# A change to a kernel

A Trainium2 kernel in Tile. Each change is traced through the code before it is run; then its result is given, and at the end why.

## The inputs

From the reference program:

~~~python
D_MODEL = 1024
BATCH = 1
SEQ = 512
DEPTH = 2
GRID_W = 64
CTX_LEN = 256
N_MIXERS = 3
N_HEADS = 16
N_KV_HEADS = 4
HEAD_DIM = 64
Q_PER_KV = N_HEADS // N_KV_HEADS
WINDOW = 128
ATTN_BLOCK = 128
ATTN_SCALE = HEAD_DIM ** -0.5
ROPE_BASE = 10000.0
ROPE_FREQS = HEAD_DIM // 4
CHUNK = 128
GMLP_WIDTH = D_MODEL
GMLP_GROUPS = 8
GMLP_GROUP_DIM = GMLP_WIDTH // GMLP_GROUPS
CONV_WIDTH = 3
N_EXPERTS = 16
N_EXPERT_GROUPS = 4
EXPERTS_PER_GROUP = N_EXPERTS // N_EXPERT_GROUPS
TOP_K = 2
D_EXPERT = 512
MOE_BLOCK = 128
ALPHA = (2 * DEPTH) ** 0.25
BETA = (8 * DEPTH) ** -0.25
LN_EPS = 1e-5
kernel_name = "hybrid_dit_interleaved_moe"
_drawn_inputs = setup_inputs
def setup_inputs(seed: int = 0) -> dict:
    key = jax.random.key(seed)
    keys = jax.random.split(key, 32)
    kgen = (keys[i] for i in range(32))
    D = D_MODEL
    def nrm(shape, scale):
        return jax.random.normal(next(kgen), shape, jnp.float32) * scale
    n_a = len(range(0, DEPTH, N_MIXERS))
    n_b = len(range(1, DEPTH, N_MIXERS))
    n_c = len(range(2, DEPTH, N_MIXERS))
    qkv_width = (N_HEADS + 2 * N_KV_HEADS) * HEAD_DIM
    return {
        "x": nrm((BATCH, SEQ, D), 1.0),
        "c": nrm((BATCH, D), 1.0),
        "ctx": nrm((BATCH, CTX_LEN, D), 1.0),
        "c_ctx": nrm((D,), 1.0),
        "w_mod": nrm((DEPTH, D, 6 * D), 0.5 * D ** -0.5),
        "b_mod": nrm((DEPTH, 6 * D), 0.02),
        "ln1_g": 1.0 + nrm((DEPTH, D), 0.02),
        "ln1_b": nrm((DEPTH, D), 0.02),
        "ln2_g": 1.0 + nrm((DEPTH, D), 0.02),
        "ln2_b": nrm((DEPTH, D), 0.02),
        "router_w": nrm((D, N_EXPERTS), D ** -0.5),
        "router_bias": nrm((N_EXPERTS,), 0.01),
        "moe_w1": nrm((DEPTH, N_EXPERTS, D, D_EXPERT), D ** -0.5),
        "moe_w3": nrm((DEPTH, N_EXPERTS, D, D_EXPERT), D ** -0.5),
        "moe_w2": nrm((DEPTH, N_EXPERTS, D_EXPERT, D), BETA * D_EXPERT ** -0.5),
        "a_w_qkv": nrm((n_a, D, qkv_width), D ** -0.5),
        "a_w_o": nrm((n_a, N_HEADS * HEAD_DIM, D), BETA * (N_HEADS * HEAD_DIM) ** -0.5),
        "a_sink": nrm((n_a, N_HEADS), 0.5),
        "b_w_in": nrm((n_b, D, 2 * GMLP_WIDTH), D ** -0.5),
        "b_b_in": nrm((n_b, 2 * GMLP_WIDTH), 0.02),
        "b_ln_g": 1.0 + nrm((n_b, GMLP_WIDTH), 0.02),
        "b_ln_b": nrm((n_b, GMLP_WIDTH), 0.02),
        "b_w_s": nrm((n_b, GMLP_GROUPS, CHUNK, CHUNK), 0.5 * CHUNK ** -0.5),
        "b_b_s": 1.0 + nrm((n_b, CHUNK, GMLP_GROUPS), 0.02),
        "b_w_out": nrm((n_b, GMLP_WIDTH, D), BETA * GMLP_WIDTH ** -0.5),
        "c_w_in": nrm((n_c, D, 3 * D), D ** -0.5),
        "c_w_conv": nrm((n_c, CONV_WIDTH, D), CONV_WIDTH ** -0.5),
        "c_w_out": nrm((n_c, D, D), BETA * D ** -0.5),
    }
def setup_inputs(seed=0):
    import zlib
    import numpy as np
    out = dict(_drawn_inputs(seed))
    spreads = {}
    factors = {'ctx': 5.907,
     'b_mod': 3.123,
     'a_sink': 64.0,
     'b_b_in': 8.0,
     'b_ln_g': 64.0,
     'b_ln_b': 64.0,
     'b_b_s': 38.935,
     'router_bias': 2.708}
    for name, (base, spread) in spreads.items():
        noise = np.random.default_rng([zlib.crc32(name.encode()), seed]).standard_normal(out[name].shape)
        drawn = base * np.exp(spread * noise) if base else spread * noise
        out[name] = jnp.asarray(drawn.astype(out[name].dtype))
    for name, factor in factors.items():
        out[name] = (out[name] * factor).astype(out[name].dtype)
    return out
~~~

## The kernel

This version passes the check below. Parts that the changes do not touch are left out, as marked.

~~~python
import math
from contextlib import ExitStack, contextmanager
import concourse.bass as bass
import concourse.tile as tile
from concourse import mybir
from concourse._compat import with_exitstack
F32 = mybir.dt.float32
F32R = mybir.dt.float32r
BF = mybir.dt.bfloat16
I32 = mybir.dt.int32
AF = mybir.ActivationFunctionType
OP = mybir.AluOpType
AX = mybir.AxisListType
ALPHA = 4.0 ** 0.25
EPS = 1e-5
D = 1024
T = 512
NT = 4
E = 16
NEG = -1.0e30
OOB = 16384.0
NS, NP, NU = 28, 12, 8
LOOK = 25
VIS = ([(-1, 128), (-1, 128), (0, 128), (1, 128), (6, 64), (7, 64), (2, 128), (3, 128), (8, 64), (9, 64), (4, 128),
        (5, 128), (10, 64), (11, 64), (12, 64), (13, 64)],
       [(-1, 128), (-1, 128), (4, 64), (5, 64), (0, 320), (6, 64), (1, 256), (7, 64), (8, 64), (2, 192), (9, 64),
        (3, 128), (10, 64), (11, 64), (12, 64), (13, 64)])
NOV = 10
NR = E - 2
def units_of(l):
    r, row = [], NOV * 128
    for v, (_, cap) in enumerate(VIS[l]):
        for o in range(0, cap, 128):
            r.append((v, o, min(128, cap - o), row))
            row += r[-1][2]
    return r, row
UNITS = [units_of(l)[0] for l in range(2)]
ZR = [units_of(l)[1] - 128 for l in range(2)]
C_ID, C_COS, C_SIN, C_T16, C_PAIR, C_MISC, C_CAP, C_KEEP = 0, 128, 384, 640, 896, 912, 944, 1072
C_MP, C_MN, C_IOTA, C_TRI, C_SEL, C_SELX, C_END = 1072, 1200, 1328, 1456, 1584, 1712, 1840
def make_consts():
    import numpy as np
    a = np.zeros((128, C_END), np.float32)
    i = np.arange(128)
    a[:, C_ID:C_ID + 128] = np.eye(128)
    a[:, C_MP:C_MP + 128] = np.where(i[None, :] < i[:, None], NEG, 0.0)
    a[:, C_MN:C_MN + 128] = np.where(i[None, :] > i[:, None], NEG, 0.0)
    tok = np.arange(T)
    fr = np.power(np.float32(10000.0), -np.arange(16, dtype=np.float32) / np.float32(16))
    ar = (tok // 64).astype(np.float32)[:, None] * fr[None, :]
    ac = (tok % 64).astype(np.float32)[:, None] * fr[None, :]
    ang = np.concatenate([ar, ar, ac, ac], -1).astype(np.float32)
    cos, sin = np.cos(ang), np.sin(ang)
    sgn = np.tile(np.concatenate([-np.ones(16), np.ones(16)]), 2)[None, :]
    a[:, C_COS:C_COS + 256] = cos.reshape(4, 128, 64).transpose(1, 0, 2).reshape(128, 256)
    a[:, C_SIN:C_SIN + 256] = (sin * sgn).reshape(4, 128, 64).transpose(1, 0, 2).reshape(128, 256)
    a[:, C_IOTA:C_IOTA + 128] = i[None, :]
    a[:, C_TRI:C_TRI + 128] = (i[:, None] < i[None, :])
    a[:, C_SEL:C_SEL + 128] = (i % 32 == 0)[:, None]
    a[:, C_SELX:C_SELX + 128] = (i % 32 == 16)[:, None]
    o = np.arange(16)
    a[:, C_T16:C_T16 + 256] = (o[None, :] <= o[:, None]).astype(np.float32).reshape(1, 256)
    j = np.arange(4)
    a[:, C_PAIR:C_PAIR + 16] = (j[None, :] < j[:, None]).astype(np.float32).reshape(1, 16)
    a[:, C_MISC] = i
    a[:, C_MISC + 1:C_MISC + 5] = j[None, :]
# ... lines 67 to 79 left out
def hybrid_kernel(ctx: ExitStack, tc: tile.TileContext, A, out):
    nc = tc.nc
    V, SC, PE, GP, SP = nc.vector, nc.scalar, nc.tensor, nc.gpsimd, nc.sync
    cst = ctx.enter_context(tc.tile_pool(name="cst", bufs=1))
    S = ctx.enter_context(tc.tile_pool(name="s", bufs=NS))
    XP = ctx.enter_context(tc.tile_pool(name="xp", bufs=6))
    sm = ctx.enter_context(tc.tile_pool(name="sm", bufs=1))
    ps = ctx.enter_context(tc.tile_pool(name="ps", bufs=2, space=bass.MemoryType.PSUM))
    dr = ctx.enter_context(tc.tile_pool(name="dr", bufs=1, space=bass.MemoryType.DRAM))
    pass
    uid = [0]
    def nid():
        uid[0] += 1
        return uid[0]
    def slot(shape, dt=F32, nm="s"):
        return S.tile(shape, dt, name=f"{nm}{nid()}", tag="s")
    def xslot(shape, dt=F32, nm="x"):
        return XP.tile(shape, dt, name=f"{nm}{nid()}", tag="x")
    def pslot():
        return PP[0].tile([128, 640], F32, name=f"P{nid()}", tag="P")
    def hslot(shape, dt=F32, nm="h"):
        return PP[0].tile(shape, dt, name=f"{nm}{nid()}", tag="h")
    def uslot(shape, dt=F32, nm="u"):
        return PP[0].tile(shape, dt, name=f"{nm}{nid()}", tag="u")
    def psA():
        return ps.tile([128, 1024], F32, name=f"pa{nid()}", tag="A", bufs=2)
    def psB():
        return ps.tile([128, 512], F32, name=f"pb{nid()}", tag="B", bufs=2)
    def psT(dt=F32):
        return ps.tile([128, 512], dt, name=f"pt{nid()}", tag="T", bufs=2)
    def small(shape, dt=F32, nm="m", bufs=2):
        return sm.tile(shape, dt, name=f"{nm}_{nid()}", tag=nm, bufs=bufs)
    def tt2(shape, dt=F32, nm="t"):
        return sm.tile(shape, dt, name=f"{nm}_{nid()}", tag="t2", bufs=9)
# ... lines 114 to 118 left out
    for j in range(48):
        pieces += [("mt", 1, j)]
        if 20 <= j < 20 + 2 * NOV and j % 2:
            pieces += [("zero", (j - 20) // 2)]
    pieces += [("wo", j) for j in range(8)]
    def moe_pieces(l):
        r, us = [], UNITS[l]
        def use(v, js):
            r.extend(p for p in [("moe", l, v, j) for j in js] if p not in r)
        for i, (v, o, n, row) in enumerate(us):
            use(v, range(8))
            if i:
                use(us[i - 1][0], range(8, 12))
            if i == 1:
                use(v, range(8, 12))
        use(us[-1][0], range(8, 12))
        return r
# ... lines 136 to 140 left out
    KSPLIT = ("qkv", "wo", "winv", "winu", "wout")
    raws, pairs, wdma = {}, {}, [None]
    issued, nsplit = [0], [0]
    LS, LR = [4], [8]
    limit = [pos["moe", 0, 2, 0]]
    regs = {}
    def issue(n):
        while issued[0] < min(n, limit[0]):
# ... lines 149 to 154 left out
            if p[0] == "zero":
                with tc.issue_after(wdma[0].ins):
                    SP.dma_start(ydr[p[1] * 128:(p[1] + 1) * 128, :].rearrange("p (a b) -> p a b", b=128),
                                 zero[:, None, :].to_broadcast([128, D // 128, 128]))
# ... lines 159 to 166 left out
            issued[0] += 1
    why = "an expert's number, and a count of blocks that the number of tokens bounds"
    def fetch(l, r, j, t):
        if (l, r) not in regs:
            regs[l, r] = nc.values_load(RT[l]["int"][0:1, r:r + 1], engines=[mybir.EngineType.SP], min_val=0,
                                        max_val=E - 1, skip_runtime_bounds_check_because=why)
        SP.dma_start(t, A["moe"][l, bass.ds(regs[l, r], 1), j].rearrange("a p n -> (a p) n"))
    def split(src):
        hi = slot([128, 1024], F32R, "wh")
        lo = slot([128, 1024], F32R, "wl")
        SC.copy(hi, src)
        V.tensor_sub(lo, src, hi.bitcast(F32))
        return hi, lo
    def ensure_split(n):
        while nsplit[0] < min(n, limit[0]):
            p = pieces[nsplit[0]]
            if p[0] not in KSPLIT:
                if p[0] == "zero":
                    issue(nsplit[0] + 1)
                elif nsplit[0] not in used:
                    return
            else:
                issue(nsplit[0] + 1)
                pairs[p] = split(raws[p])
            nsplit[0] += 1
    used = set()
    def raw(*p):
        i = pos[p]
        used.add(i)
        issue(i + 1)
        return raws[p]
    def hl(*p):
        ensure_split(pos[p] + 1)
        return pairs[p]
    def adv(*p):
        i = pos[p]
        issue(i + 1 + LR[0])
        ensure_split(i + 1 + LS[0])
        issue(i + 1 + LS[0] + LR[0])
    zero = cst.tile([128, 128], F32, name="zero")
    GP.memset(zero, 0.0)
    cols = cst.tile([128, 328], F32, name="cols")
    SP.dma_start(cols, A["cols"])
# ... lines 210 to 217 left out
    cc = cst.tile([128, C_KEEP], F32, name="cc")
    SP.dma_start(cc, A["consts"][:, :C_KEEP])
    issue(10)
    sinkv = cst.tile([128, 16], F32, name="sinkv")
    SP.dma_start(sinkv, A["sink"].to_broadcast([128, 16]))
    rb = cst.tile([128, 16], F32, name="rb")
    SP.dma_start(rb, A["rbias"].to_broadcast([128, 16]))
    onesf = cst.tile([128, 128], F32, name="onesf")
    GP.memset(onesf, 1.0)
    idf = cc[:, C_ID:C_ID + 128]
    cs = cst.tile([128, 8, 32], F32, name="cs")
    SC.activation(cs[:, :, 0:16], cvec[:, 0:8, None].to_broadcast([128, 8, 16]), AF.Silu)
    SC.activation(cs[:, :, 16:32], cvec[:, 8:16, None].to_broadcast([128, 8, 16]), AF.Silu)
    sel2 = cst.tile([128, 2], F32R, name="sel2")
    V.tensor_copy(sel2[:, 0:1], ct[:, C_SEL - C_KEEP:C_SEL - C_KEEP + 1])
    V.tensor_copy(sel2[:, 1:2], ct[:, C_SELX - C_KEEP:C_SELX - C_KEEP + 1])
    idr = cst.tile([128, 128], F32R, name="idr")
    V.tensor_copy(idr, idf)
    idb = cst.tile([128, 128], BF, name="idb")
    V.tensor_copy(idb, idf)
    mk = cst.tile([128, 2, 128], BF, name="mk")
    V.tensor_copy(mk.rearrange("p a b -> p (a b)"), ct[:, C_MP - C_KEEP:C_MP - C_KEEP + 256])
    iotab = cst.tile([128, 128], BF, name="iotab")
    V.tensor_copy(iotab, ct[:, C_IOTA - C_KEEP:C_IOTA - C_KEEP + 128])
    trib = cst.tile([128, 128], BF, name="trib")
    V.tensor_copy(trib, ct[:, C_TRI - C_KEEP:C_TRI - C_KEEP + 128])
    onesb = cst.tile([128, 128], BF, name="onesb")
    V.memset(onesb, 1.0)
    selr = cst.tile([128, 128], F32R, name="selr")
    V.tensor_copy(selr, ct[:, C_SEL - C_KEEP:C_SEL - C_KEEP + 128])
    nsink = cst.tile([128, 16], F32, name="nsink")
    V.tensor_scalar(nsink, sinkv, -1.0, None, op0=OP.mult)
    aux = cst.tile([128, 4, 4], BF, name="aux")
    GP.memset(aux, 0.0)
    V.tensor_copy(aux[:, :, 0], cc[:, C_MISC:C_MISC + 1].to_broadcast([128, 4]))
    V.tensor_copy(aux[:, :, 1], cc[:, C_MISC + 1:C_MISC + 5])
    GP.memset(aux[:, :, 2], 1.0)
    mdr = dr.tile([8, D], F32, name="mdr")
    hdr = dr.tile([T, D], F32, name="hdr")
    ydr = dr.tile([max(ZR) + 1, D], F32, name="ydr")
    for z in ZR:
        SP.dma_start(ydr[z:z + 1, :].rearrange("o (a b) -> (o a) b", b=128), zero[0:8, :])
    mcol = cst.tile([128, 16, 2], F32, name="mcol")
    mv = [cst.tile([128, 48], F32, name=f"mv{l}") for l in range(2)]
# ... lines 262 to 290 left out
    def gemt(l, j):
# ... lines 292 to 294 left out
        else:
            GP.tensor_mul(w, w, srow[0])
            SC.activation(w, w, AF.Identity, accum_out=mv[l][:, j:j + 1])
        adv("mt", l, j)
# ... lines 299 to 311 left out
    def load_row(ap, nm="row", alloc=slot, q=SC):
        t = alloc([128, D], F32, nm)
        q.dma_start(t, ap.to_broadcast([128, D]))
        return t
# ... lines 316 to 322 left out
    def hsplit(src, hi, lo, k, col, n):
        g, b = mcol[:, 8 + k, col:col + 1], mcol[:, k, col:col + 1]
        tmp = tt2([128, 512], F32, "ht")[:, :n]
        V.tensor_scalar(tmp, src, g, b, op0=OP.mult, op1=OP.add)
        SC.activation(hi, src, AF.Identity, bias=b, scale=g)
        V.tensor_sub(lo, tmp, hi.bitcast(F32))
    cT, hT = {}, {}
    att = ExitStack()
    PP = [att.enter_context(tc.tile_pool(name="ph", bufs=8))]
# ... lines 332 to 347 left out
    def proj(p, h, i, w, c):
        r = slice(i * 128, (i + 1) * 128)
        for j in range(4):
            wh, wl = hl(w, 4 * c + j)
            for kk in range(2):
                k = 2 * j + kk
                hh, hlo = h[k]
                o = slice(kk * 512, kk * 512 + 512)
                PE.matmul(p, hh[:, r], wh[:, o], start=(k == 0), stop=False)
                PE.matmul(p, hh[:, r], wl[:, o], start=False, stop=False)
                PE.matmul(p, hlo[:, r], wh[:, o], start=False, stop=(k == 7))
    def rope(p, t, nh):
        n = nh * 64
        t1 = tt2([128, 512], F32, "rp1")[:, :n]
        t2 = tt2([128, 512], F32, "rp2")[:, :n]
# ... lines 363 to 379 left out
    def flush():
        while todo:
            todo.pop(0)()
# ... lines 383 to 396 left out
        V.tensor_tensor(kl, kv_, kh.bitcast(F32), op=OP.subtract)
        def tail():
            for s, src in ((0, kh), (1, kl)):
                pt = psT(F32R)
                for g in range(4):
                    PE.transpose(pt[:, g * 128:(g + 1) * 128], src[:, g].rearrange("p a d -> p (a d)"), idr)
                pv = pt.bitcast(F32).rearrange("p (g n) -> p g n", g=4)
                cp = SC.copy if s == 0 else V.tensor_copy
                if i < 4:
                    for b in range(2):
                        cp(kT[s][b][:, :, i * 128:(i + 1) * 128], pv[:, 2 * b:2 * b + 2])
                else:
                    cp(kTc[s][:, :, (i - 4) * 128:(i - 3) * 128], pv)
# ... lines 410 to 414 left out
    def gem(n):
        for _ in range(n):
            if nmod[0] < 96:
                gemt(nmod[0] // 48, nmod[0] % 48)
                nmod[0] += 1
# ... lines 420 to 431 left out
        def tail():
            for s in range(2):
                pt = psT(F32R)
                for h in range(4):
                    PE.transpose(pt[:, h * 128:(h + 1) * 128], qbs[s][:, h].rearrange("p a d -> p (a d)"), idr)
                (SC.copy if s == 0 else V.tensor_copy)(qT[c, t][:, s * 4:s * 4 + 4, :],
                                                       pt.bitcast(F32).rearrange("p (g n) -> p g n", g=4))
# ... lines 439 to 445 left out
    OT = {}
    LR[0] = 6
    def att_unit(t, p, prev):
# ... lines 449 to 452 left out
        P = {}
# ... lines 454 to 482 left out
    def att_pv(t, p, P, kbs, es):
        po = psB()
        dg = [tt2([128, 4, 128], F32, "dg") for _ in range(2)]
        for a in range(2):
            GP.tensor_tensor(dg[a], idf[:, None, :].to_broadcast([128, 4, 128]),
                             es[:, a * 4:a * 4 + 4, None].to_broadcast([128, 4, 128]), op=OP.mult)
        nb = len(kbs)
        late = []
        for i, kb in enumerate(kbs):
# ... lines 492 to 499 left out
            def mm(i=i, kb=kb, tl=tl):
                for a in range(2):
                    g = 2 * p + a
                    PE.matmul(po[a * 64:(a + 1) * 64, :], Vt[kb // 3][:, kb % 3, g * 64:(g + 1) * 64], tl[:, a, :],
                              start=(i == 0), stop=(i == nb - 1), skip_group_check=True)
            if late:
                late.pop()()
# ... lines 507 to 520 left out
    PP[0] = att.enter_context(tc.tile_pool(name="pp", bufs=NP))
# ... lines 522 to 531 left out
    PP[0] = ctx.enter_context(tc.tile_pool(name="pu", bufs=NU))
    def ln_stats(z, w):
        st = small([128, 2, 6], F32, w + "st")
        for i in range(2):
            V.bn_stats(st[:, i, :], z[:, i * 512:(i + 1) * 512])
        return ln_rstd(st, w)
    def ln_rstd(st, w):
        mv = small([128, 2], F32, w + "mv")
        V.bn_aggr(mv, st)
        v = small([128, 3], F32, w + "nv")
        V.tensor_scalar(v[:, 0:1], mv[:, 1:2], EPS, None, op0=OP.add)
        y = newton([v[:, i:i + 1] for i in range(3)], w)
        nmr = small([128, 1], F32, w + "nm")
        V.scalar_tensor_tensor(nmr, mv[:, 0:1], -1.0, y, op0=OP.mult, op1=OP.mult)
        return y, nmr
    @contextmanager
    def in_order(*engines):
        traced = nc.cur_bb.bb.instructions
        n = len(traced)
        yield
        before = {}
        for i in traced[n:]:
            for e in engines:
                if i.engine == e.engine:
                    if e in before:
                        tc.add_manual_dep(i, before[e].name, mybir.DependencyInfo(
                            mybir.DependencyClass.NoSync, mybir.DependencyReason.DATA), reason="order")
                    before[e] = i
    def last_norm(l, X, py, gf):
        R = RT[l]
# ... lines 562 to 568 left out
        def rows(t, u, y):
            for n in range(2):
                PE.matmul(o[t][n], R["oT"][n * 64:n * 64 + 64, u, t * 128:(t + 1) * 128], y[n * 64:n * 64 + 64, :],
                          start=(u == 0), stop=(u == 1))
        for t in range(4):
            rows(t, 0, R["yp"])
        def add(t, n):
            ns = slice(n * 512, n * 512 + 512)
            V.scalar_tensor_tensor(X[t][:, ns], o[t][n], 1.0, X[t][:, ns], op0=OP.mult, op1=OP.add,
                                   accum_out=s[:, t, n:n + 1])
        def mean(t):
            V.tensor_scalar(nmu[:, t:t + 1], s[:, t, 0:1], s[:, t, 1:2], -1.0 / D, op0=OP.add, op1=OP.mult)
            for n in range(2):
                j = tt2([128, 512], F32, "sq")
                SC.activation(j, X[t][:, n * 512:n * 512 + 512], AF.Square, bias=nmu[:, t:t + 1],
                              accum_out=q[:, t, n:n + 1])
        def var(t):
            w = v[t // 2][:, 0, t % 2:t % 2 + 1]
            V.tensor_scalar(w, q[:, t, 0:1], q[:, t, 1:2], 1.0 / D, op0=OP.add, op1=OP.mult)
            V.tensor_scalar(w, w, EPS, None, op0=OP.add)
        def norm(i):
            var(2 * i)
            var(2 * i + 1)
            y = newton([v[i][:, k] for k in range(3)], "x", 2)
            nmr = small([128, 2], F32, "xm")
            V.tensor_mul(nmr, nmu[:, 2 * i:2 * i + 2], y)
            return y, nmr
        with in_order(PE, V, SC):
            V.scalar_tensor_tensor(ys, py, R["gs"][:, 1:2], gf, op0=OP.mult, op1=OP.mult)
            for t in range(4):
                rows(t, 1, ys)
# ... lines 600 to 608 left out
        V.tensor_scalar(yi, v[0].bitcast(I32), 1, None, op0=OP.arith_shift_right)
        V.tensor_scalar(v[1], v[0], 0.25, None, op0=OP.mult)
        V.tensor_scalar(yi, yi, -1, 0x5F3759DF, op0=OP.mult, op1=OP.add)
        V.tensor_scalar(v[2], v[0], 0.0625, None, op0=OP.mult)
# ... lines 613 to 622 left out
    RT = {}
    NG = [ZR[l] // 128 + 1 - NOV for l in range(2)]
    def ln1_rows(l):
        ga = load_row(mdr[l * 4:l * 4 + 1, :], alloc=uslot)
        G = load_row(mdr[l * 4 + 2:l * 4 + 3, :], alloc=uslot)
        B = load_row(mdr[l * 4 + 1:l * 4 + 2, :], alloc=uslot)
        g1 = load_row(A["ln1_g"][l:l + 1, :], alloc=uslot)
        b1 = load_row(A["ln1_b"][l:l + 1, :], alloc=uslot)
        t = uslot([128, D], F32, "row")
        GP.tensor_mul(t, G, b1)
        GP.tensor_add(B, B, t)
        V.tensor_mul(G, G, g1)
        SC.mul(g1, g1, ALPHA)
        SC.mul(b1, b1, ALPHA)
        gc = small([128, 8], F32, "gc", 1)
        bc = small([128, 8], F32, "bc", 1)
# ... lines 639 to 649 left out
        R = {}
# ... lines 651 to 654 left out
        V.tensor_copy(R["be"], q[:, 0:16])
# ... lines 656 to 659 left out
        RT[l] = R
        return ga, g1, b1, G, B
    def out_half(l, name, n, lh, x, ga, t, lg):
        p = psA()[:, 0:512]
# ... lines 664 to 675 left out
        def logits():
            pt = psT()
            for k in range(4):
                PE.transpose(pt[:, k * 128:(k + 1) * 128], x[:, n * 512 + k * 128:n * 512 + (k + 1) * 128], idf)
            zt = tt2([128, 512], F32, "zt")
            SC.copy(zt, pt)
            for k in range(4):
                PE.matmul(lg[:, t * 16:(t + 1) * 16], zt[:, k * 128:(k + 1) * 128], RT[l]["rwg"][:, n * 4 + k, :],
                          start=(t + n + k == 0), stop=(n + k == 4), skip_group_check=True)
        return logits
    def route(l, s):
        R = RT[l]
# ... lines 688 to 691 left out
        def order(v, n, r, a, b):
            vj = v[:, :, None, :].to_broadcast([128, n, 4, 4])
            vi = v[:, :, :, None].to_broadcast([128, n, 4, 4])
            V.tensor_tensor(a, vj, vi, op=OP.is_equal)
            V.tensor_tensor(a, a, pair[:, None, :, :].to_broadcast([128, n, 4, 4]), op=OP.mult)
            V.tensor_tensor(b, vj, vi, op=OP.is_gt)
            V.tensor_add(a, a, b)
            V.tensor_reduce(r, a, axis=AX.X, op=OP.add)
# ... lines 700 to 702 left out
        V.scalar_tensor_tensor(w2, rank, 1.5, ss, op0=OP.is_lt, op1=OP.mult)
# ... lines 704 to 715 left out
            for a in range(t):
                PE.matmul(o, onesb, R["sel"][:, a, :], start=False, stop=(a == t - 1), skip_group_check=True)
        key = R["key"].rearrange("p t e -> p (t e)")
        V.scalar_tensor_tensor(key, pp, 1.0, R["sel"].rearrange("p t e -> p (t e)"), op0=OP.add, op1=OP.mult)
        V.tensor_scalar(key, key, -1.0, None, op0=OP.add)
    def plan(l):
        R = RT[l]
        iota = cc[:, C_MISC + 8:C_MISC + 8 + NR]
        pp = psB()[:, :16]
        for t in range(4):
            PE.matmul(pp, onesb, R["sel"][:, t, :], start=(t == 0), stop=(t == 3))
        cu = small([128, NR], F32, "pcu", 1)
        V.scalar_tensor_tensor(cu, pp[:, 2:], 16.0, iota, op0=OP.mult, op1=OP.subtract)
        a = tt2([128, NR, NR], F32, "pa")
        V.tensor_tensor(a, cu[:, None, :].to_broadcast([128, NR, NR]), cu[:, :, None].to_broadcast([128, NR, NR]),
                        op=OP.is_gt)
        rk = small([128, NR], F32, "prk", 1)
        V.tensor_reduce(rk, a, axis=AX.X, op=OP.add)
        pm = R["pm"] = small([128, NR, NR], F32, "ppm", 1)
        V.tensor_tensor(pm, rk[:, None, :].to_broadcast([128, NR, NR]), iota[:, :, None].to_broadcast([128, NR, NR]),
                        op=OP.is_equal)
        q = tt2([128, NR, NR], F32, "pq")
        V.tensor_tensor(q, pm, cc[:, None, C_MISC + 10:C_MISC + 10 + NR].to_broadcast([128, NR, NR]), op=OP.mult)
        eb = small([128, NR], F32, "peb", 1)
        V.tensor_reduce(eb, q, axis=AX.X, op=OP.add)
        R["int"] = small([128, NR + 1], I32, "pint", 1)
        V.tensor_copy(R["int"][:, 0:NR], eb)
        con = cc[:, C_CAP + 64 * l:C_CAP + 64 * l + 32].rearrange("p (a e) -> p a e", a=2)
        cb = R["cb"] = small([128, 2, 16], F32, "pcb", 1)
        V.tensor_copy(cb[:, :, 0:2], con[:, :, 0:2])
        q = tt2([128, 2, NR, NR], F32, "pq")
        V.tensor_tensor(q, pm.rearrange("p r e -> p e r")[:, None].to_broadcast([128, 2, NR, NR]),
                        con[:, :, None, 2:].to_broadcast([128, 2, NR, NR]), op=OP.mult)
        V.tensor_reduce(cb[:, :, 2:], q, axis=AX.X, op=OP.add)
        ov = small([128, 16], F32, "pov", 1)
        V.tensor_tensor(ov, pp, cb[:, 0, :], op=OP.subtract)
        nb = R["nb"] = small([128, 16], F32, "pnb", 1)
        V.tensor_scalar(nb, ov, 0.5, None, op0=OP.is_gt)
        for lim in (128.5, 256.5):
            V.scalar_tensor_tensor(nb, ov, lim, nb, op0=OP.is_gt, op1=OP.add)
        no = small([128, 1], F32, "pno", 1)
        V.tensor_reduce(no, nb, axis=AX.X, op=OP.add)
        V.tensor_copy(R["int"][:, NR:], no)
        R["n"] = nc.values_load(R["int"][0:1, NR:], min_val=0, max_val=NOV, skip_runtime_bounds_check_because=why)
        def places():
            kr = R["kr"] = small([128, 4, 16], F32, "pkr", 1)
            V.tensor_copy(kr[:, :, 0:2], R["key"][:, :, 0:2])
            for i in range(2):
                ts = slice(2 * i, 2 * i + 2)
                q = tt2([128, 2, NR, NR], F32, "pq")
                V.tensor_tensor(q, R["key"][:, ts, None, 2:].to_broadcast([128, 2, NR, NR]),
                                pm[:, None].to_broadcast([128, 2, NR, NR]), op=OP.mult)
                V.tensor_reduce(kr[:, ts, 2:], q, axis=AX.X, op=OP.add)
        def rows():
            def al(x):
                return x[:, None, :].to_broadcast([128, 4, 16])
            cum = R["cum"] = small([128, 16], F32, "pcm", 1)
            q = tt2([128, 16, 16], F32, "pq")
            V.tensor_tensor(q, cc[:, C_T16:C_T16 + 256].rearrange("p (a b) -> p a b", a=16),
                            nb[:, None, :].to_broadcast([128, 16, 16]), op=OP.mult)
            V.tensor_reduce(cum, q, axis=AX.X, op=OP.add)
            dl = small([128, 16], F32, "pdl", 1)
            V.tensor_sub(dl, cum, nb)
            V.scalar_tensor_tensor(dl, dl, 128.0, cb[:, 0, :], op0=OP.mult, op1=OP.subtract)
            V.tensor_sub(dl, dl, cb[:, 1, :])
            m = small([128, 4, 16], F32, "pm", 1)
            V.tensor_tensor(m, R["key"], al(cb[:, 0, :]), op=OP.is_ge)
            V.tensor_tensor(m, m, al(dl), op=OP.mult)
            Q = small([128, 4, 16], F32, "pQ", 1)
            V.tensor_tensor(Q, R["key"], al(cb[:, 1, :]), op=OP.add)
            V.tensor_add(Q, Q, m)
            V.scalar_tensor_tensor(Q, Q, 4096.0, R["sel"], op0=OP.add, op1=OP.mult)
            ab = small([128, 2, 4], F32, "pab", 1)
            V.tensor_reduce(ab[:, 0, :], Q, axis=AX.X, op=OP.max)
            V.tensor_reduce(ab[:, 1, :], Q, axis=AX.X, op=OP.add)
            V.tensor_sub(ab[:, 1, :], ab[:, 1, :], ab[:, 0, :])
            is_a = R["isa"] = small([128, 4, 16], F32, "pia", 1)
            V.tensor_tensor(is_a, Q, ab[:, 0, :, None].to_broadcast([128, 4, 16]), op=OP.is_equal)
            V.tensor_scalar(ab, ab, -4096.0, None, op0=OP.add)
            mv_ = small([128, 2, 4], F32, "pmv", 1)
            V.tensor_scalar(mv_, ab, ZR[l] - 0.5, None, op0=OP.is_lt)
            V.scalar_tensor_tensor(mv_, ab, -float(ZR[l]), mv_, op0=OP.add, op1=OP.mult)
            R["row"] = small([128, 2, 4], I32, "prow", 1)
            V.tensor_scalar(R["row"], mv_, float(ZR[l]), None, op0=OP.add)
        def gates():
            s, g, is_a = R["s"], R["gw"], R["isa"]
            den = small([128, 4], F32, "rdn", 1)
# ... lines 803 to 812 left out
            for u in range(2):
                q = tt2([128, 4, NR], F32, "pq")
                r = VIS[l][u - 2][0]
                V.tensor_tensor(q, g[:, :, 2:], pm[:, None, r, :].to_broadcast([128, 4, NR]), op=OP.mult)
                V.tensor_reduce(R["gl"][:, u, :], q, axis=AX.X, op=OP.add)
        return places, rows, gates
    def tokens(gi, hot, n):
        p = psB()
        for i in range(n):
            for t in range(4):
                oh = small([128, 128], BF, "oh", 6)
                hot(oh, i, t)
                PE.matmul(p[:, i * 4:i * 4 + 4], oh, aux[:, t, :], start=(i == 0 and t == 0), stop=(t == 3),
                          skip_group_check=True)
        r = small([128, NOV, 4], F32, "sr")[:, :n]
        V.tensor_copy(r.rearrange("p a b -> p (a b)"), p[:, :n * 4])
        ix = small([128, NOV], F32, "six")[:, :n]
        iv = small([128, NOV], F32, "siv")[:, :n]
        V.scalar_tensor_tensor(ix, r[:, :, 1], 128.0, r[:, :, 0], op0=OP.mult, op1=OP.add)
        V.tensor_scalar(iv, r[:, :, 2], -OOB, OOB, op0=OP.mult, op1=OP.add)
        V.tensor_add(gi, ix, iv)
    def slots(l, g0, g1):
        R = RT[l]
        def hot(oh, i, t):
            for v, o, n, row in UNITS[l]:
                c = row - (NOV + g0 + i) * 128
                if 0 <= c < 128:
                    k = R["key"][:, t, v:v + 1] if v < 2 else R["kr"][:, t, VIS[l][v][0] + 2:VIS[l][v][0] + 3]
                    V.tensor_scalar(oh[:, c:c + n], iotab[:, :n], k, -float(o), op0=OP.subtract, op1=OP.is_equal)
        tokens(R["gi"][:, g0:g1], hot, g1 - g0)
    last = [None]
    def gather(gi, xg=None):
        if xg is None:
            xg = uslot([128, D], F32, "xg")
        GP.memset(xg, 0.0)
        last[0] = GP.indirect_dma_start(out=xg, out_offset=None, in_=hdr,
                                        in_offset=bass.IndirectOffsetOnAxis(ap=gi, axis=0),
                                        bounds_check=T - 1, oob_is_err=False)
        return xg
    def to_xT(xg, xt=None):
        xt = xt or uslot([128, 8, 128], F32, "xt")
        for a in range(2):
            pt = psT()
            for k in range(4):
                c = (a * 4 + k) * 128
                PE.transpose(pt[:, k * 128:(k + 1) * 128], xg[:, c:c + 128], idf)
            (SC.copy if a else V.tensor_copy)(xt[:, a * 4:a * 4 + 4, :], pt.rearrange("p (k n) -> p k n", k=4))
        return xt
    def gemm1(n, xt, c, get, adv):
        p = psA() if n == 128 else psB()
        for k in range(8):
            w = get(k)
            for h in range(2):
                o = p[:, h * 512:h * 512 + 512] if n == 128 else p[h * 64:h * 64 + 64, :]
                PE.matmul(o.rearrange("p (m c) -> p m c", m=2), xt[:, k, c:c + n],
                          w.rearrange("p (m h c) -> p h m c", m=2, h=2)[:, h], start=(k == 0), stop=(k == 7),
                          skip_group_check=True)
            adv()
        return p
    def glu(n, p):
        m = n // 64
        s = tt2([128, m, 256], F32, "si")
        pv = p.rearrange("p (h c) -> p h c", h=m)
        SC.activation(s, pv[:, :, :256], AF.Silu)
        V.tensor_mul(s, s, pv[:, :, 256:])
        return s
    def to_hT(n, s):
        pt = psT()
        m = n // 32
        sv = s.rearrange("p h c -> p (h c)")
        for k in range(m):
            PE.transpose(pt[:, k * 128:(k + 1) * 128], sv[:, k * 128:(k + 1) * 128], idf)
        hh = tt2([128, m * 128], F32, "hh")
        SC.copy(hh, pt[:, :m * 128])
        if n == 128:
            return [hh[:, f * 128:(f + 1) * 128] for f in range(4)]
        return [hh[:, f % 2 * 128 + f // 2 * 64:f % 2 * 128 + f // 2 * 64 + 64] for f in range(4)]
    def gemm2(n, ht, get, adv):
        py = psA() if n == 128 else psB()
        for f in range(4):
            w = get(8 + f)
            for h in range(2):
                o = py[:, h * 512:h * 512 + 512] if n == 128 else py[h * 64:h * 64 + 64, :]
                PE.matmul(o, ht[f], w[:, h * 512:h * 512 + 512], start=(f == 0), stop=(f == 3), skip_group_check=True)
            adv()
        return py
    def store(n, row, py, gf, ys=None):
        ys = ys or uslot([128, n * 8], F32, "ys")
        V.tensor_mul(ys, py, gf[n])
        if n == 128:
            GP.dma_start(ydr[row:row + 128, :], ys)
        else:
            for h in range(2):
                GP.dma_start(ydr[row:row + 64, h * 512:h * 512 + 512], ys[h * 64:h * 64 + 64, :])
    def last_slots(l):
        R = RT[l]
        R["oT"] = slot([128, 2, 512], F32, "oT")
        R["gs"] = small([128, 2], F32, "gs", 1)
        q = psB()
        for u in range(2):
            pt = psT()
            k = VIS[l][u - 2][0] + 2
            for t in range(4):
                oh = small([128, 2, 64], F32, "ohf", 2)
                V.tensor_scalar(oh, iotab[:, None, 0:64].to_broadcast([128, 2, 64]), R["kr"][:, t, k:k + 1], None,
                                op0=OP.is_equal)
                oh = oh.rearrange("p a b -> p (a b)")
                PE.transpose(pt[:, t * 128:(t + 1) * 128], oh, idf)
                PE.matmul(q[:, u:u + 1], oh, R["gl"][:, u, t:t + 1], start=(u + t == 0), stop=(t == 3),
                          skip_group_check=True)
            SC.copy(R["oT"][:, u, :], pt)
        V.tensor_copy(R["gs"], q[:, 0:2])
    def collect(l, a, alloc):
        R = RT[l]
        for t in range(4):
            R["y", t, a] = alloc([128, D], F32, "y")
            GP.indirect_dma_start(out=R["y", t, a], out_offset=None, in_=ydr[:ZR[l] + 1, :],
                                  in_offset=bass.IndirectOffsetOnAxis(ap=R["row"][:, a, t:t + 1], axis=0),
                                  bounds_check=ZR[l], oob_is_err=False)
    def combine(l, a, X):
        R = RT[l]
        for t in range(4):
            V.scalar_tensor_tensor(X[t], R["y", t, a], R["g"][:, a, t:t + 1], X[t], op0=OP.mult, op1=OP.add)
    def moe(l, rest, X):
        R = RT[l]
        gfr = mdr[l * 4 + 3:l * 4 + 4, :]
        gf = {128: load_row(gfr, alloc=xslot), 64: xslot([128, 512], F32, "gfh")}
        for h in range(2):
            SC.dma_start(gf[64][h * 64:h * 64 + 64, :], gfr[:, h * 512:h * 512 + 512].to_broadcast([64, 512]))
        xg = {}
        for g in range(2):
            slots(l, g, g + 1)
            xg[g] = gather(R["gi"][:, g:g + 1])
        places, rows, gates = plan(l)
        with tc.issue_after(last[0].ins):
            rest(0, 2)
        more(l, gf)
        first = pos["moe", l, 0, 0]
        limit[0] = len(pieces) if l else pos["winu", 0]
        done = [0]
        units = UNITS[l]
        n = len(units)
        xt = {0: to_xT(xg[0])}
        pend = None
        def stage(i):
            v = units[i][0]
            lastuse = i + 1 == n or units[i + 1][0] != v
            def adv():
                if lastuse:
                    done[0] += 1
                    issue(first + done[0] + LOOK)
            return lambda j: raw("moe", l, v, j), adv
        def fin():
            i, ht = pend
            py = gemm2(units[i][2], ht, *stage(i))
            if i < n - 2:
                store(units[i][2], units[i][3], py, gf)
            elif i == n - 2:
                R["yp"] = slot([128, 512], F32, "ys")
                V.scalar_tensor_tensor(R["yp"], py, R["gs"][:, 0:1], gf[64], op0=OP.mult, op1=OP.mult)
            return py
        for i, (v, o, m, row) in enumerate(units):
            g, c = row // 128 - NOV, row % 128
            p = gemm1(m, xt[g], c, *stage(i))
            s = glu(m, p)
            if i == 0:
                places()
                slots(l, 2, 4)
                rows()
            if c == 0 and g + 2 < NG[l]:
                xg[g + 2] = gather(R["gi"][:, g + 2:g + 3])
                if i == 0:
                    with tc.issue_after(last[0].ins):
                        rest(2, 4)
            if c + m == 128 and g + 1 < NG[l]:
                xt[g + 1] = to_xT(xg[g + 1])
                if i and g + 3 < NG[l]:
                    slots(l, g + 3, g + 4)
            if i == n // 2:
                gates()
            if i == n - 4:
                last_slots(l)
            if pend:
                fin()
            if i == n - 2:
                collect(l, 1, uslot)
                collect(l, 0, slot)
            if i == n - 1:
                combine(l, 1, X)
            pend = (i, to_hT(m, s))
        py = fin()
        combine(l, 0, X)
        limit[0] = len(pieces) if l else pos["moe", 1, 2, 0]
        return py, gf[64]
    def more(l, gf):
        R = RT[l]
        n, nb, cb = R["n"], R["nb"], R["cb"]
        ys = uslot([128, D], F32, "ys")
        xg = uslot([128, D], F32, "xg")
        xt = uslot([128, 8, 128], F32, "xt")
        pre = [slot([128, 1024], F32, "over") for _ in range(3)]
        e16 = cc[:, C_MISC + 8:C_MISC + 8 + NOV]
        cum, sh = small([128, 16], F32, "oc", 1), [128, NOV, 16]
        one, eo = small(sh, F32, "oo", 1), small([128, NOV], F32, "oe", 1)
        ko, off = small([128, 4, NOV], F32, "ok", 1), small([128, 16], F32, "of", 1)
        oi, oj = small([128, NOV], I32, "oi", 1), small([128, NOV], I32, "oj", 1)
        def lists():
            q = tt2([128, 16, 16], F32, "pq")
            V.tensor_tensor(q, cc[:, C_T16:C_T16 + 256].rearrange("p (a b) -> p a b", a=16),
                            nb[:, None, :].to_broadcast([128, 16, 16]), op=OP.mult)
            V.tensor_reduce(cum, q, axis=AX.X, op=OP.add)
            q = tt2(sh, F32, "pq")
            V.tensor_tensor(q, cum[:, None, :].to_broadcast(sh), e16[:, :, None].to_broadcast(sh), op=OP.is_le)
            V.tensor_reduce(eo, q, axis=AX.X, op=OP.add)
            V.tensor_scalar(eo, eo, 15.0, None, op0=OP.min)
            V.tensor_copy(oi, eo)
            V.tensor_tensor(one, eo[:, :, None].to_broadcast(sh),
                            cc[:, None, C_MISC + 8:C_MISC + 24].to_broadcast(sh), op=OP.is_equal)
            V.tensor_sub(off, cum, nb)
            V.scalar_tensor_tensor(off, off, -128.0, cb[:, 0, :], op0=OP.mult, op1=OP.add)
            q = tt2(sh, F32, "pq")
            V.tensor_tensor(q, one, off[:, None, :].to_broadcast(sh), op=OP.mult)
            V.tensor_reduce(eo, q, axis=AX.X, op=OP.add)
            V.scalar_tensor_tensor(eo, e16, 128.0, eo, op0=OP.mult, op1=OP.add)
            for t in range(4):
                q = tt2(sh, F32, "pq")
                V.tensor_tensor(q, one, R["key"][:, t, None, :].to_broadcast(sh), op=OP.mult)
                V.tensor_reduce(ko[:, t, :], q, axis=AX.X, op=OP.add)
            V.tensor_tensor(ko, ko, eo[:, None, :].to_broadcast([128, 4, NOV]), op=OP.subtract)
            def hot(oh, i, t):
                V.tensor_scalar(oh, iotab, ko[:, t, i:i + 1], None, op0=OP.is_equal)
            tokens(oj, hot, NOV)
        def block(i):
            gather(oj[:, i:i + 1], xg)
            e = nc.values_load(oi[0:1, i:i + 1], engines=[mybir.EngineType.SP], min_val=0, max_val=E - 1,
                               skip_runtime_bounds_check_because=why)
            src = A["moe"][l, bass.ds(e, 1)].rearrange("a j p n -> (a j) p n")
            def get(j):
                SP.dma_start(pre[j % 3], src[j])
                return pre[j % 3]
            to_xT(xg, xt)
            s = glu(128, gemm1(128, xt, 0, get, lambda: None))
            py = gemm2(128, to_hT(128, s), get, lambda: None)
            store(128, i * 128, py, gf, ys)
        with tc.If(n > 0):
            lists()
            block(0)
            for i in range(1, NOV):
                with tc.If(n > i):
                    block(i)
    def mix_out(l, name, X, lh):
        ga, g1, b1, G, B = ln1_rows(l)
        for j in range(8):
            hl(name, j)
        LS[0], LR[0] = 0, 8
        s = small([128, 4, 16], F32, "rs", 1)
        lg = psB()[:, 0:64]
        st = small([128, 4, 2, 6], F32, "ast", 1)
        for n in range(2):
            for t in range(4):
                f = out_half(l, name, n, lh, X[t], ga, t, lg)
                V.bn_stats(st[:, t, n, :], X[t][:, n * 512:(n + 1) * 512])
                f()
                if n:
                    x = X[t]
                    rstd, nmr = ln_rstd(st[:, t], "a")
                    def sig(t=t, rstd=rstd, nmr=nmr):
                        R = RT[l]
                        u = small([128, 16], F32, "ru")
                        V.scalar_tensor_tensor(u, R["se"], nmr, R["be"], op0=OP.mult, op1=OP.add)
                        V.scalar_tensor_tensor(u, lg[:, t * 16:(t + 1) * 16], rstd, u, op0=OP.mult, op1=OP.add)
                        SC.activation(s[:, t, :], u, AF.Sigmoid)
                    sig()
                    SC.activation(x, x, AF.Identity, bias=nmr, scale=rstd)
                    def to_h(t=t, x=x):
                        h = uslot([128, D], F32, "h")
                        for ns in [slice(0, 1024)] if t < 3 else [slice(0, 512), slice(512, 1024)]:
                            V.tensor_mul(h[:, ns], x[:, ns], G[:, ns])
                            (V if t == 3 else GP).tensor_add(h[:, ns], h[:, ns], B[:, ns])
                        SC.dma_start(hdr[t * 128:(t + 1) * 128, :], h)
                    if t < 3:
                        to_h()
            adv(name, 4 * n + 3)
        issue(pos["moe", l, 2, 0])
        RT[l]["s"] = s
        route(l, s)
        to_h()
        def rest(t0, t1):
            for t in range(t0, t1):
                GP.tensor_mul(X[t], X[t], g1)
                GP.tensor_add(X[t], X[t], b1)
        return rest
    X0 = [xslot([128, D], F32, "x") for _ in range(4)]
    for t in range(4):
        SC.dma_start(X0[t], A["x"][t])
    rest = mix_out(0, "wo", X0, lambda t, c, s: OT[t, c // 4][:, s, (c % 4) * 128:(c % 4 + 1) * 128])
    py, gf = moe(0, rest, X0)
    binv = load_row(A["binv"], alloc=uslot)
    X = X0
    lg2 = load_row(A["ln2_g"][0:1, :], alloc=uslot)
    lb2 = load_row(A["ln2_b"][0:1, :], alloc=uslot)
    for j in range(4):
        hl("winv", j)
    gc = small([128, 8], F32, "gc2", 1)
    bc = small([128, 8], F32, "bc2", 1)
    V.tensor_mul(gc, mv[1][:, 8:16], lncol[:, 0, 2, :])
    V.tensor_mul(bc, mv[1][:, 8:16], lncol[:, 0, 3, :])
    V.tensor_add(bc, bc, mv[1][:, 0:8])
    gT = [(slot([128, 2, 512], F32R, "gh"), slot([128, 2, 512], F32R, "gl")) for _ in range(4)]
    gk = {k: (gT[k // 2][0][:, k % 2, :], gT[k // 2][1][:, k % 2, :]) for k in range(8)}
    vv = [slot([128, D], F32, "v") for t in range(4)]
    def pre(t):
        x = X[t]
        ts = slice(t * 128, (t + 1) * 128)
        for a in range(2):
            pt = psT()
            for k in range(4):
                c = (a * 4 + k) * 128
                PE.transpose(pt[:, k * 128:(k + 1) * 128], x[:, c:c + 128], idf)
            tmp = tt2([128, 512], F32, "ht")
            for k in range(4):
                kk = a * 4 + k
                o, i = tmp[:, k * 128:(k + 1) * 128], pt[:, k * 128:(k + 1) * 128]
                if k > 3:
                    SC.activation(o, i, AF.Identity, bias=bc[:, kk:kk + 1], scale=gc[:, kk:kk + 1])
                else:
                    V.tensor_scalar(o, i, gc[:, kk:kk + 1], bc[:, kk:kk + 1], op0=OP.mult, op1=OP.add)
            for b in range(2):
                hi, lo = gT[a * 2 + b]
                tv = tmp[:, b * 256:(b + 1) * 256].rearrange("p (k n) -> p k n", k=2)
                SC.copy(hi[:, :, ts], tv)
                f = V.tensor_sub(lo[:, :, ts], tv, hi[:, :, ts].bitcast(F32))
        GP.tensor_mul(x, x, lg2)
        GP.tensor_add(x, x, lb2)
        return f
    def vhalf(t, n):
        ns = slice(n * 512, n * 512 + 512)
        p = psB()
        proj(p, gk, t, "winv", n)
        v = vv[t][:, ns]
        V.tensor_add(v, p, binv[:, ns])
        SC.activation(v, v, AF.Gelu_apprx_tanh)
    def vnorm(t):
        v = vv[t]
        rstd, nmr = ln_stats(v, "c")
        SC.activation(v, v, AF.Identity, bias=nmr, scale=rstd)
    for t, (y, nmr) in zip((0, 2), last_norm(0, X, py, gf)):
        for i in range(2):
            SC.activation(X[t + i], X[t + i], AF.Identity, bias=nmr[:, i:i + 1], scale=y[:, i:i + 1])
    with in_order(V, SC):
        pre(0)
        pre(1)
# ... lines 1165 to 1188 left out
    for f in range(8):
# ... lines 1190 to 1211 left out
        gated.append(gp)
    rest = mix_out(1, "wout", X, lambda t, c, s: gated[c][:, s, t * 128:(t + 1) * 128])
    py, gf = moe(1, rest, X)
    g2 = load_row(A["ln2_g"][1:2, :])
    b2 = load_row(A["ln2_b"][1:2, :])
    for t, (y, nmr) in zip((0, 2), last_norm(1, X, py, gf)):
        for i in range(2):
            x = X[t + i]
            SC.activation(x, x, AF.Identity, bias=nmr[:, i:i + 1], scale=y[:, i:i + 1])
            V.tensor_mul(x, x, g2)
            (GP if t == 0 else V).tensor_add(x, x, b2)
            SP.dma_start(out[0, (t + i) * 128:(t + i + 1) * 128, :], x)
def host_arrays(inputs):
# ... lines 1225 to 1263 left out
def kernel(**inputs):
    import concourse.bacc as _bacc
    from concourse.bass_utils import run_bass_kernel_spmd as _run
    nc = _bacc.Bacc("TRN2", target_bir_lowering=False, num_devices=1)
    arrays = host_arrays(inputs)
    A = {k: nc.dram_tensor("in_" + k, a.shape, mybir.dt.from_np(a.dtype), kind="ExternalInput").ap()
         for k, a in arrays.items()}
    out = nc.dram_tensor("out_x", (1, T, D), F32, kind="ExternalOutput").ap()
    with tile.TileContext(nc, schedule_with_timeline_sim=True) as tc:
        hybrid_kernel(tc, A, out)
    r = _run(nc, [{"in_" + k: a for k, a in arrays.items()}], core_ids=[0])
    return r.results[0]["out_x"]
~~~

## The check

Each version is built for the chip and then run in the instruction-level simulator with its race detector on. The run must end, and the outputs must be finite and agree with the reference within bounds. A version can fail by a data race, a semaphore race, a deadlock, NaN or inf, wrong values, a read of memory that it has not written, or a refusal by the build. The simulator fills memory that was never written with NaN and refuses most reads of bytes that still belong to an earlier tile. Tile gives a tile its slot at its first write; tiles of one tag take their slots in the order in which the code first writes them, while other ready work may be reordered; a deadlock over slots is found when the kernel is built. The race detector takes semaphore waits and drains, with what follows from them, as order. Queue order serves between TensorE's matmuls and transposes, except in the row-tile case below; on another engine it does not order a compute instruction's write after an earlier compute instruction's read, whatever the distance. It also counts as data races, when nothing orders them, two engines on one PSUM bank and 32-partition quadrant, reads included; two matmuls from different row tiles of one tiling mode into one bank and quadrant; and two Pool instructions in which different Q7 cores both read or both write the same 16 partitions, the cores being counted from each operand's start partition. A wait on an engine's compute instruction covers its earlier compute instructions. Most reads of SBUF or PSUM bytes last written under another tensor's name are refused, padding included.

## Change 1, to the kernel above

~~~diff
--- before.py
+++ after.py
@@ -20,7 +20,7 @@
 NEG = -1.0e30
 OOB = 16384.0
 NS, NP, NU = 28, 12, 8
-LOOK = 25
+LOOK = 22
 VIS = ([(-1, 128), (-1, 128), (0, 128), (1, 128), (6, 64), (7, 64), (2, 128), (3, 128), (8, 64), (9, 64), (4, 128),
         (5, 128), (10, 64), (11, 64), (12, 64), (13, 64)],
        [(-1, 128), (-1, 128), (4, 64), (5, 64), (0, 320), (6, 64), (1, 256), (7, 64), (8, 64), (2, 192), (9, 64),
@@ -756,7 +756,6 @@
         no = small([128, 1], F32, "pno", 1)
         V.tensor_reduce(no, nb, axis=AX.X, op=OP.add)
         V.tensor_copy(R["int"][:, NR:], no)
-        R["n"] = nc.values_load(R["int"][0:1, NR:], min_val=0, max_val=NOV, skip_runtime_bounds_check_because=why)
         def places():
             kr = R["kr"] = small([128, 4, 16], F32, "pkr", 1)
             V.tensor_copy(kr[:, :, 0:2], R["key"][:, :, 0:2])
@@ -944,9 +943,7 @@
             slots(l, g, g + 1)
             xg[g] = gather(R["gi"][:, g:g + 1])
         places, rows, gates = plan(l)
-        with tc.issue_after(last[0].ins):
-            rest(0, 2)
-        more(l, gf)
+        rest(0, 4)
         first = pos["moe", l, 0, 0]
         limit[0] = len(pieces) if l else pos["winu", 0]
         done = [0]
@@ -981,9 +978,6 @@
                 rows()
             if c == 0 and g + 2 < NG[l]:
                 xg[g + 2] = gather(R["gi"][:, g + 2:g + 3])
-                if i == 0:
-                    with tc.issue_after(last[0].ins):
-                        rest(2, 4)
             if c + m == 128 and g + 1 < NG[l]:
                 xt[g + 1] = to_xT(xg[g + 1])
                 if i and g + 3 < NG[l]:
@@ -1000,13 +994,16 @@
             if i == n - 1:
                 combine(l, 1, X)
             pend = (i, to_hT(m, s))
+            if i == 3:
+                more(l, gf)
         py = fin()
         combine(l, 0, X)
         limit[0] = len(pieces) if l else pos["moe", 1, 2, 0]
         return py, gf[64]
     def more(l, gf):
         R = RT[l]
-        n, nb, cb = R["n"], R["nb"], R["cb"]
+        nb, cb = R["nb"], R["cb"]
+        n = nc.values_load(R["int"][0:1, NR:], min_val=0, max_val=NOV, skip_runtime_bounds_check_because=why)
         ys = uslot([128, D], F32, "ys")
         xg = uslot([128, D], F32, "xg")
         xt = uslot([128, 8, 128], F32, "xt")
@@ -1099,8 +1096,8 @@
         to_h()
         def rest(t0, t1):
             for t in range(t0, t1):
-                GP.tensor_mul(X[t], X[t], g1)
-                GP.tensor_add(X[t], X[t], b1)
+                V.tensor_mul(X[t], X[t], g1)
+                V.tensor_add(X[t], X[t], b1)
         return rest
     X0 = [xslot([128, D], F32, "x") for _ in range(4)]
     for t in range(4):
~~~

### Trace

1. The diff, hunk by hunk.
- `LOOK = 22` replaces 25: it sets how far `issue(first + done[0] + LOOK)` runs ahead on tag "s" (NS = 28).
- `R["n"] = nc.values_load(...)` leaves `plan`; `more` gets a local `n` from `R["int"][0:1, NR:]`.
- `rest(0, 4)` replaces `rest(0, 2)` under `issue_after`, and `more(l, gf)` leaves the place before the loop.
- `rest(2, 4)` under `issue_after` leaves trip i = 0.
- `if i == 3: more(l, gf)` follows `pend = (i, to_hT(m, s))`; it touches tags "u", "s", "t2", PSUM tags A, B and T, and DRAM `ydr` rows 0 to 1279.
- `rest` multiplies and adds on `V`, not `GP`, in place on X[0..3].

2. `rest` on V. The operands X[t], g1 and b1 are [128, 1024] F32 in SBUF, all starting at partition 0. A two-input VectorE instruction with both inputs in quadrant 0 is legal, and the Trainium skill's VectorE hang condition needs inputs that start in different quadrants. The arithmetic stays fp32.

3. Does dropping `issue_after` drop a needed wait? Those edges were NoSync edges on instructions of the gather's own engine, so they only placed GP work in its queue. Data dependencies remain: X[t] is read by `to_h` (`V.tensor_mul(h[:, ns], x[:, ns], G[:, ns])`) and by the transposes in `logits`, and g1 and b1 are written by `SC.mul(g1, g1, ALPHA)`. Tile tracks these accesses per tile and emits the waits, V after V included. `combine` comes at i = n - 1 and after the last `fin`, behind the four `rest` updates in the code, so X is scaled before anything is added to it.

4. g1 and b1 sit in tag "u" (8 slots). Formerly they lived until `rest(2, 4)`, after the third gather was written. Now their last reader is traced before the loop. Their lifetime in traced order is shorter, so this relieves "u".

5. The moved `values_load`. The writer of the bytes is `V.tensor_copy(R["int"][:, NR:], no)` in `plan`, which is called before the loop. `R["int"]` is tag "pint" with one buffer; its next tile is written in the next layer's `plan`, after this `more`. No other use of `R["n"]` is printed: `more` was its reader. `why` and `NR` are in scope. The name holds.

6. Other tiles `more` reads, now after trips 0 to 3. `nb` ("pnb") and `cb` ("pcb") have one buffer each and are not rewritten in `places`, `rows` or `slots`; `places` and `rows` write pkr, pcm, pdl, pm, pQ, pab, pia, pmv, prow and t2. `R["key"]` is allocated on left-out lines; `rows` reads it without writing it, and `gates` runs at n // 2, later than 3. `cc` is constant. `gf[128]` is still needed by later stores.

7. Tag "s", layer 0, by hand. The units begin 128, 128, 128, 128, 64, 64, one unit per expert, so `lastuse` is true every time. At the end of trip 3, gemm1 has run for units 0 to 3 (32 pieces) and gemm2 for units 0 to 2 (12 pieces): done = 44. Issued from `first` = 44 + 22 = 66, live = 22. The three `pre` tiles make 25 of 28. Could an issued weight need a slot that is freed only behind the If? The 66 loads need 66 - 28 = 38 releases at least, and 44 uses precede the If in the code. Earlier, `more` stood at 24 issued pieces plus 3, that is 27, so any other long-lived "s" tile was already limited to one; 25 leaves more room.

8. The piece order is not exactly the use order: v1's 8 to 11 are loaded before v2's 0 to 7 but used afterwards. `use` lists v0 0-7, v1 0-7, v0 8-11, v1 8-11, v2 0-7, v3 0-7, v2 8-11, v4 0-7, v3 8-11, v5 0-7, v4 8-11. The first 66 include every piece of the 44 used, and the four v3 8-11 for the pending `fin`. Those four sit in slots before the If and are read after it; `pre` takes free slots, not theirs.

9. Layer 1: units 128, 128, 64, 64, then (0, 320) in three. At i = 3 done is again 44, live 22, plus 3. On trips 4 to 6 `lastuse` holds back `done` for the 12 pieces of that expert, but `raw` issues whatever index it needs and the cap of LOOK pieces is smaller than before. At the end, `oT`, `yp` and four `y` tiles take six slots: a last-moment total of 22 + 6 = 28 even if the whole look-ahead were live, where the older number gave 31 and needed releases. No new pressure.

10. Tag "u" at `more`. Layer 0, trip 3: g = 3, c = 0, m = 128, so `xg[5]` is gathered and `xt[4]` is made from `xg[4]`. `fin` for unit 2 has written a `ys`, whose store needs nothing later. Live: xg[5], xt[4], perhaps that `ys`; then the block's xg, xt, ys. That is six of 8. Layer 1, trip 3: row 1280 + 320, g = 2, c = 64, c + m = 128, so xt[3] is made and xg[4] is waiting: also six. The pending unit's `ys` is written after the If, when the three are free.

11. Tag "t2" (9) across the If: `pend` holds one `hh`. In the If, `lists` writes `pq` tiles one after another, and each block has `si` and `hh`. About three are live together, plus the pending one. No cycle.

12. PSUM across the If. At the end of trip 3, `glu` has consumed `p`, and `to_hT` has copied `pt` into `hh`. No accumulation group is open; `fin` for unit 3 starts its own group with `start=(f == 0)`. In the block, gemm1 and gemm2 take psA, `to_xT` and `to_hT` take psT, `tokens` takes psB; two buffers each, consumed in turn. Two live PSUM tiles do not share a bank.

13. DRAM. `more` stores to `ydr[i * 128 ...]`, blocks 0 to 9, rows below 1280; unit stores use rows from 1280 up. `collect` reads `ydr[:ZR[l] + 1, :]` at i = n - 2, which follows trip 3 (n is well above 5 in both layers), so the read depends on these writes as tracked. `hdr`, read by `gather(oj...)`, is rewritten only in the next `mix_out`.

14. SP registers across the If. Pieces of v4 and v5 are loaded through `regs[l, r]`, read before the If, and v4's 10 and 11 come after it with the same value. Does the value still hold? It is defined in code that every path runs, and `n` itself is likewise used across the nested Ifs after one load. The expert number `e` is a separate `values_load`, and `issue` is never called inside `more`, so no entry of `regs` is created on a conditional path. That last point is the one that could have failed.

15. `in_order` reads `nc.cur_bb.bb.instructions` on entry. Its printed uses, in `last_norm` and after it, come after `moe` and contain no call to `more`, so they stay inside one block.

16. Weighing: no fault found. The riskiest new access is the mid-loop `more` with the weight ring full and a pending `hh`; it closes on `LOOK = 22`, 22 + 3 = 25 of 28 slots, and on `pend = (i, to_hT(m, s))` whose data lies in its own t2 slot. The left-out lines of `issue` and the allocation of `R["key"]` leave a residue of doubt, as does a register value that outlives an If. The forecast is a pass.

Verdict before the run: it passes the check (chance of passing: 83 in 100).

### Result

The version deadlocked.

~~~text
DeadlockException: Deadlock detected!
Tile pcb_1704_7596 (needed by I-7597, InstTensorCopy from kernel.py::745) is waiting for a slot of tag 'pcb' of pool 'sm' (bufs=1); all of that tag's slots are held by pcb_792_3498.
Tile row1676_7522 (needed by I-7523, InstDMACopy from kernel.py::314) is waiting for a slot of tag 'x' of pool 'xp' (bufs=6); all of that tag's slots are held by gfh765_3426, row764_3424, x639_2832, x640_2833, x641_2834, x642_2835.
Tile ohf_1291_5664 (needed by I-5665, InstTensorScalarPtr from kernel.py::916) is waiting for a slot of tag 'ohf' of pool 'sm' (bufs=2); all of that tag's slots are held by ohf_1289_5656, ohf_1290_5660.
Tile pq_941_3997 (needed by I-3996, BassTileConditionalBlock from kernel.py::1054) is waiting for a slot of tag 't2' of pool 'sm' (bufs=9); only 1 of that tag's slots is held (by hh_927_3974), but this control-flow block can't start until as many are free as its body uses.
If the tiles on a line above must be live at the same time, raise bufs= for their tag or give some of them another tag.
  line 1269, in kernel: with tile.TileContext(nc, schedule_with_timeline_sim=True) as tc:
~~~

## Trying a fix

The conditional block from `more` asks for tag "t2" (9 slots); one is held by `hh_927_3974`, and the message says that the block starts only when as many slots are free as its body uses. With one held and eight free, the body must claim all nine: `lists` and the blocks write many more than nine `pq`, `si` and `hh` tiles in turn. The held `hh` is unit 3's, made by `to_hT(m, s)`; its reader, `fin`, comes on trip 4, after the If. Hence `if i == 3: more(l, gf)` after `pend` closes the cycle; pcb, row and ohf are later waits, likely consequences. An earlier place in the trip meets live `s` or `hh`. A repair must finish the pending unit before `more` and not repeat it. A larger `bufs` may simply be claimed too.

~~~diff
--- before.py
+++ after.py
@@ -996,4 +996,6 @@
             pend = (i, to_hT(m, s))
             if i == 3:
+                fin()
+                pend = None
                 more(l, gf)
         py = fin()
~~~

After `fin`, the `hh` has its last reader before the If, so all nine t2 slots can free; trip 4 skips `fin`. Done becomes 48 and 70 pieces are issued, so 22 weights plus three `pre` tiles still make 25 of 28. Tag "u" needs about six of 8 at most. PSUM tiles of unit 3 are consumed before the If. Remaining risks are another tag that the block claims whole, left-out lines, and registers kept across the If. Chance of passing: 82 in 100.

The patched version passed the check.

The run confirms that finishing unit 3 before `more` lets the build find slots and the version pass; it was not run on a chip. The patch cures the fault for the check and keeps the mid-loop `more`. It gives up the one overlap in which `fin` for unit 3 follows unit 4's first GEMM. The try's "must" was too strict: finishing the unit first is not the only repair. Giving the pending `hh` a tag of its own, as the message suggests, or reusing one `pq` tile in `lists` and one `si` and one `hh` across the blocks, are other places to mend.

## Why change 1 failed

Tile schedules an `If` as one discrete unit, and the message adds the rule that decides the case: the block starts only when as many slots of a tag are free as its body uses. A tile held from before with its reader after the block therefore counts against that demand. Before the change, `more` stood ahead of the loop, where no unit's `hh` was pending, so all nine could be free.

On a chip. The build stops while the instructions are being ordered, so no program exists and nothing reaches a chip.

The trace in hindsight. Step 11 went wrong. It visited the right tag and the right pending tile, then said "About three are live together, plus the pending one. No cycle." It assumed that the If takes slots as its tiles come alive, one after another, as straight-line code does, and did not count the tiles in the body.

The printed code gave the count: seven `tt2(..., "pq")` tiles in `lists` (one, two, and four in `for t in range(4)`), plus `si` and `hh` in `block(0)` alone, against `bufs=9` in `tt2`. A demand for all nine beside a held `hh` was the thing to test.

Step 16 repeated the error by closing the risk on "its own t2 slot": holding that slot is what blocked the If. The "s" count of steps 7 to 9 concerned a tag that the message does not list. The patched version leaves the body's demand as it was and takes the held tile away.

To carry over. When a Tile `If` is moved to a place where a tile is pending across it, count per tag every tile that the body uses, wherever its `tile()` call stands, not those live at once. Where that count of tiles used reaches `bufs`, no tile of the tag that the body does not use may be held from before with a last use that cannot be scheduled ahead of the If; where it is smaller, the two together must fit in `bufs`. A count above `bufs` is not by itself a fault: the earlier kernel's body made forty `oh` tiles in `tokens` on six slots and passed.
